# Transformer forward pass using fp32 products split into two float32r parts

A Trainium2 kernel in Tile, and a series of changes to it. Each change is traced through the code, then its result is given.

The kernel streams weight chunks from `A["w"]` into staging tiles and splits each 1024-column unit into `hi` (a rounded float32r copy on ScalarE) and `lo` (the remainder, subtracted on VectorE). `take` advances `self.pos` by one per 128-column block and calls `split_to` a few units ahead, while `fm` and `tm` issue the matmuls that accumulate `hi` and `lo` products in PSUM. Generators handed to `spawn` carry the work other than the weight matmuls (norms, attention heads, FFN gates), and `tick` resumes each one once `self.pos` has reached its due position. `run` wraps everything in `self.tc.manual_schedule()`, so the issue order is the order in which the code and its ticks run, and tracked tile accesses supply the semaphores. In `ffn_layer` each of 22 up-projection units passes through `gate`, which scales by `self.r` unless the unit's input was already normalised, applies a three-tap convolution from a padded `ub` buffer, and writes the split gated product for the down projection.

## The inputs

The reference program's inputs, by name, type and shape:

~~~text
x: float32 [1, 256, 1024]
rel_bias: float32 [32, 16]
attn_norm: float32 [4, 1024]
ffn_norm: float32 [4, 1024]
w_o: float32 [4, 1024, 1024]
da_w_qkv: float32 [2, 1024, 3072]
da_lambda: float32 [2, 4, 64]
da_subln: float32 [2, 128]
sb_w_qkv: float32 [1, 1024, 3072]
sw_w_qkv: float32 [1, 1024, 1536]
sw_sinks: float32 [1, 16]
ffn_w_up: float32 [4, 1024, 5504]
ffn_conv_w: float32 [4, 3, 5504]
ffn_conv_b: float32 [4, 5504]
ffn_w_down: float32 [4, 2752, 1024]
final_norm: float32 [1024]
mem_2: float32 [1, 256, 1024]
ffn1_pre_g_2: float32 [1, 1024]
ffn1_w_gate_2: float32 [1, 1024, 2816]
ffn1_w_up_2: float32 [1, 1024, 2816]
ffn1_w_down_2: float32 [1, 2816, 1024]
ffn1_post_g_2: float32 [1, 1024]
mix_pre_g_2: float32 [1, 1024]
w_in_2: float32 [1, 1024, 2048]
pool_w_2: float32 [1, 4, 128, 128]
pool_scale_2: float32 [1, 512]
w_out_2: float32 [1, 1024, 1024]
mix_post_g_2: float32 [1, 1024]
xa_pre_g_2: float32 [1, 1024]
mem_g_2: float32 [1, 1024]
xa_wq_2: float32 [1, 1024, 1024]
xa_wkv_2: float32 [1, 1024, 2048]
xa_wo_2: float32 [1, 1024, 1024]
xa_post_g_2: float32 [1, 1024]
ffn2_pre_g_2: float32 [1, 1024]
ffn2_w_gate_2: float32 [1, 1024, 2816]
ffn2_w_up_2: float32 [1, 1024, 2816]
ffn2_w_down_2: float32 [1, 2816, 1024]
ffn2_post_g_2: float32 [1, 1024]
~~~

## The kernel

This version passes the check below. Parts that the changes do not touch are left out, as marked.

~~~python
import math
from contextlib import ExitStack, contextmanager
import numpy as np
import concourse.bacc as bacc
import concourse.bass as bass
import concourse.tile as tile
from concourse import bass_utils, mybir
F32 = mybir.dt.float32
F32R = mybir.dt.float32r
AF = mybir.ActivationFunctionType
OP = mybir.AluOpType
AX = mybir.AxisListType
PSUM = bass.MemoryType.PSUM
DRAM = bass.MemoryType.DRAM
P = 128
T = 256
D = 1024
KT = 8
DEPTH = 4
D_FF = 2752
D_FF2 = 2816
NEG = -1e30
EPS = 1e-6
N_UNITS = 564
N_CHUNKS = N_UNITS // 2
PLAN = [
# ... lines 27 to 34 left out
MIX_PLAN = dict(steps=(7, 13, 9, 7, 19, 1), last=(6, 17, 9, 10, 2, 7), norm="VVVV")
R_WAIT = (0, 4)
AHEAD = (3, 4, 4, 4)
XA_STEPS = (0, 13, 3, 6)
PACE = dict(mix=13, xa=8, ffn2=3)
NORM_AT = (24, 12, 16, 11)
V_AT = (6, 5, 4, 6)
POST_AT = (4, 3)
LAG = (9, 7, 8, 9)
WARM = 12
G1 = 2
SWITCH = 5
DIRECT_LAG = 7
GAINS = (
    ["attn_norm%d" % i for i in range(DEPTH)] + ["ffn_norm%d" % i for i in range(DEPTH)]
    + ["final_norm", "ffn1_pre_g_2", "ffn1_post_g_2", "mix_pre_g_2", "mix_post_g_2", "xa_pre_g_2",
       "mem_g_2", "xa_post_g_2", "ffn2_pre_g_2", "ffn2_post_g_2"]
)
GAIN_COL = {n: KT * i for i, n in enumerate(GAINS)}
SUBLN_COL = KT * len(GAINS)
PSCALE_COL = SUBLN_COL + 2
SINK_COL = PSCALE_COL + 4
CONV_COL = SINK_COL + 32
N_UP = 43
N_VEC = CONV_COL + DEPTH * 4 * N_UP
SW_HEADS = []
for _p in range(2):
    for _r in range(4):
        SW_HEADS.append((8 * _p + _r, 8 * _p + 4 + _r))
def up_cols(i):
    if i < 21:
        return [np.arange(128 * i, 128 * i + 128), np.arange(D_FF + 128 * i, D_FF + 128 * i + 128)]
    a = np.arange(128 * 21, D_FF)
    return [np.concatenate([a, D_FF + a])]
def t5_bucket(dist):
    d = np.maximum(dist, 0)
    large = 16 + (np.log(np.maximum(d, 1).astype(np.float32) / 16) / math.log(8.0) * 16).astype(np.int32)
    return np.where(d < 16, d, np.minimum(large, 31))
class Act:
    def __init__(self, hl, stacked=None):
        self.hl, self.h, self.l, self.done, self.stacked = hl, hl[:, 0], hl[:, 1], set(), stacked
class Net:
    def __init__(self, tc, ctx, A):
# ... lines 78 to 82 left out
        pool = lambda n, b, **k: ctx.enter_context(tc.tile_pool(name=n, bufs=b, **k))
# ... lines 84 to 86 left out
        self.wsp = pool("wsp", 5)
        self.tmp = pool("tmp", 2)
        self.pu = pool("pu", 3, space=PSUM)
        self.psd = pool("psd", 5, space=PSUM)
        self.dram = pool("dram", 1, space=DRAM)
        self.rec = []
        self.pos = 0
        self.n_dma = 0
        self.n_split = 0
        self.chunks = {}
        self.wunits = {}
        self.AHEAD = 3
        self.acc = {}
        self.summed = {}
        self.late = None
        self.bt_bufs = 3
        self.lag = LAG[0]
        self.v_at = 5
    def dma_to(self, c):
        while self.n_dma <= min(c, N_CHUNKS - 1):
            i = self.n_dma
            t = self.stage.tile([P, 2048], F32, tag="stage", name="stage")
            if i == 0:
                for q in range(4):
                    qs = slice(q * 512, q * 512 + 512)
                    self.nc.sync.dma_start(out=t[:, qs], in_=self.A["w"][i, :, qs])
                    if q == 2:
                        j = 2 * q
                        self.nc.sync.dma_start(out=self.x[:, j:j + 2], in_=self.A["xT"][:, j:j + 2])
            else:
                n = 2 if i == 1 else 1
                for q in range(n):
                    qs = slice(q * 2048 // n, (q + 1) * 2048 // n)
                    self.nc.sync.dma_start(out=t[:, qs], in_=self.A["w"][i, :, qs])
                    if i == 1 and q == 0:
                        self.nc.sync.dma_start(out=self.x[:, 6:8], in_=self.A["xT"][:, 6:8])
            self.chunks[i] = t
            self.n_dma += 1
    def split_to(self, u):
        while self.n_split <= min(u, N_UNITS - 1):
            self.dma_to(self.n_split // 2 + 3)
            gen = self.split_next(1024, self.lag)
            self.spawn(gen, next(gen))
    def split_next(self, step, lag=0):
        nc = self.nc
        i = self.n_split
        src = self.chunks[i // 2][:, (i % 2) * 1024:(i % 2) * 1024 + 1024]
        hi = self.wsp.tile([P, 1024], F32R, tag="whi", name="whi")
        lo = self.wsp.tile([P, 1024], F32R, tag="wlo", name="wlo")
        self.wunits[i] = (hi, lo)
        self.n_split += 1
        for o in range(0, 1024, step):
            s = slice(o, o + step)
            nc.scalar.activation(hi[:, s], src[:, s], AF.Copy)
            if lag:
                yield lag
            nc.vector.tensor_tensor(lo[:, s], src[:, s], hi[:, s].bitcast(F32), OP.subtract)
            yield 0
    def take(self, n=1):
        u, o = divmod(self.pos, 8)
        assert o + n <= 8
        if o <= 4 < o + n or o == 4:
            self.split_to(u + self.AHEAD)
            self.wunits.pop(u - 1, None)
        self.pos += n
        hi, lo = self.wunits[u]
        return hi[:, o * 128:(o + n) * 128], lo[:, o * 128:(o + n) * 128]
    def wblock(self, name, idx, rows, cols):
        self.rec.append((name, idx, rows, cols))
        return self.take(1)
    def mm(self, out, lhsT, rhs, start, stop):
        self.nc.tensor.matmul(out, lhsT, rhs, start=start, stop=stop, skip_group_check=True)
    def fm(self, specs, act, kts, first=True, last=True, rows=None, wide=False):
        ah, al = act.h, act.l
        for kt in kts:
            rw = rows[kt] if rows is not None else np.arange(128 * kt, 128 * kt + 128)
            while kt not in act.done:
                self.tick(act)
            for out, name, idx, cols, clear in specs:
                hi, lo = self.wblock(name, idx, rw, cols)
                start, stop = first and clear and kt == kts[0], last and kt == kts[-1]
                if wide:
                    if kt == act.stacked:
                        self.mm(out[:, 0], hi, ah[:, kt], start, False)
                        self.mm(out[:, 0], lo, al[:, kt], False, stop)
                    else:
                        self.mm(out, hi, act.hl[:, :, kt], start, False)
                        self.mm(out[:, 0], lo, ah[:, kt], False, stop)
                else:
                    self.mm(out, hi, ah[:, kt], start, False)
                    self.mm(out, hi, al[:, kt], False, False)
                    self.mm(out, lo, ah[:, kt], False, stop)
                self.tick()
    def tm(self, outs, name, idx, cols, act):
        ah, al = act.h, act.l
        n = len(cols) // 128
        shared = n == 2
        for kt in range(KT):
            rw = np.arange(128 * kt, 128 * kt + 128)
            for i in range(n):
                self.rec.append((name, idx, rw, cols[128 * i:128 * i + 128]))
            hi, lo = self.take(n)
            for t in range(2):
                ts = slice(128 * t, 128 * t + 128)
                self.mm(outs[t], ah[:, kt, ts], hi, kt == 0 and not (shared and t), False)
                self.mm(outs[t], al[:, kt, ts], hi, False, False)
                self.mm(outs[t], ah[:, kt, ts], lo, False, kt == KT - 1)
            self.tick()
    def spawn(self, gen, delay=0, act=None):
        self.side.append([self.pos + delay, gen, act])
    def tick(self, force=False):
        for item in list(self.side):
            if item in self.side and (force is True or item[0] <= self.pos or force and item[2] is force):
                try:
                    item[0] = self.pos + next(item[1])
                except StopIteration:
                    self.side.remove(item)
    def drain(self):
        while self.side:
            self.tick(True)
    def ubank(self):
        return self.pu.tile([P, 512], F32, tag="u", name="u")
    def sbank(self):
        return self.psd.tile([P, 512], F32, tag="s", name="s")
    def gain(self, name, j):
        c = GAIN_COL[name] + j
        return self.vec[:, c:c + 1]
    def pin(self):
        self.nc.scalar.preload_act_table_set("natural_log_exp_and_others")
    def zero(self, out):
        rows, n = out.shape[0], out.shape[-1]
        src = self.ones[P - rows:, 0:1].to_broadcast([rows, n])
        self.nc.scalar.activation(out, src, AF.Copy, scale=0.0)
    def exp_ln(self, out, in_, func, **kw):
        self.nc.scalar.activation(out, in_, func, **kw)
    def silu(self, out, in_):
        self.nc.scalar.activation(out, in_, AF.Silu)
    def new_act(self, tag="xt", pool=None):
        pool = pool or self.res
        return Act(pool.tile([P, 2, KT, T], F32R, tag=tag, name=tag))
    def scaled_split(self, act, j, src, gcol):
        nc = self.nc
        h, l = act.h, act.l
        act.done.add(j)
        nc.scalar.activation(h[:, j], src, AF.Copy, scale=gcol)
        nc.vector.scalar_tensor_tensor(l[:, j], src, gcol, h[:, j].bitcast(F32), op0=OP.mult, op1=OP.subtract)
    def sumsq(self, j, src, n=KT, scale=None, key="ss", late=False):
        nc = self.nc
        kw = {} if scale is None else {"scale": scale}
        if j == 0:
            self.acc[key] = self.tmp.tile([P, T], F32, tag="acc" + key, name="acc" + key, bufs=1)
            nc.scalar.activation(self.acc[key], src, AF.Square, **kw)
            return lambda: None
        sq = self.tmp.tile([P, T], F32, tag="sq", name="sq")
# ... lines 241 to 245 left out
        def add():
            nc.vector.tensor_tensor(self.acc[key], self.acc[key], sq, OP.add)
            self.summed[key] = j + 1
        return add
    def ones_sum(self, acc):
        ps = self.sbank()
        self.mm(ps[:, :T], self.ones, acc, True, self.late is None)
        if self.late is not None:
            self.mm(ps[:, :T], self.ones, self.late, False, True)
            self.late = None
        return ps[:, :T]
    def rsqrt_of(self, out, src, scale):
        nc = self.nc
        ln = self.tmp.tile([P, T], F32, tag="ln", name="ln", bufs=1)[:, 0:out.shape[-1]]
        self.exp_ln(ln, src, AF.Ln, scale=scale, bias=self.eps)
        self.exp_ln(out, ln, AF.Exp, scale=-0.5)
    def norm_r(self, key="ss"):
        r = self.tmp.tile([P, T], F32, tag="r", name="r")
        if key == "direct":
            self.rsqrt_of(r, self.total, 1.0 / D)
            return r
        assert self.summed.pop(key) == KT
        self.rsqrt_of(r, self.ones_sum(self.acc[key]), 1.0 / D)
        return r
    def start_norm(self, f=None, tok=False, delay=10, wait=0):
        self.r = self.rq = self.rtok = None
        def gen():
            while self.summed.get("ss") != KT:
                yield 1
            yield wait
            self.r = self.norm_r()
            if f is not None:
                self.rq = self.tmp.tile([P, T], F32, tag="rq", name="rq", bufs=1)
                self.nc.scalar.activation(self.rq, self.r, AF.Copy, scale=f)
            yield 8
            if tok:
                self.rtok = self.tok_r(self.r)
        self.spawn(gen(), delay)
    def start_direct(self):
        self.r = None
        def gen():
            while self.total is None:
                yield 1
            self.r = self.norm_r("direct")
        self.spawn(gen(), 8)
    def tok_r(self, r):
        ps = self.sbank()
        for t in range(2):
            self.nc.tensor.transpose(ps[:, 128 * t:128 * t + 128], r[:, 128 * t:128 * t + 128], self.ident)
        rt = self.tmp.tile([P, 2], F32, tag="rtok", name="rtok")
        self.nc.vector.tensor_copy(rt, ps[:, 0:T].rearrange("p (t c) -> p t c", t=2)[:, :, 0])
        return rt
# ... lines 298 to 301 left out
        def low():
            nc.vector.scalar_tensor_tensor(act.l[:, j], src, gcol, act.h[:, j].bitcast(F32), op0=OP.mult,
                                           op1=OP.subtract)
            act.done.add(j)
            add()
            yield 0
# ... lines 308 to 312 left out
        def step(cs, i):
            self.fm([(at(c), name, idx, cols[c], c % 2 == 0) for c in cs], act, order[i:i + 1], i == 0, i == KT - 1,
                    rows=rows)
# ... lines 316 to 327 left out
    def residual_evac(self, act, g):
        def evac(c, ps):
            self.nc.vector.tensor_tensor(self.x[:, c], self.x[:, c], ps, OP.add)
            self.feed(act, c, g)
        return evac
    def copy(self, e, out, in_):
        if e == "A":
            self.nc.scalar.activation(out, in_, AF.Copy)
        else:
            self.nc.vector.tensor_copy(out, in_)
    def q_parts(self, pool, ps):
        q = self.scaled(pool, ps, self.rq, "q", 2)
        plan = self.plan
        qs = pool.tile([P, 2, T], F32R, tag="qs", name="qs")
        def gen():
            self.copy(plan["q_hi"], qs, q.unsqueeze(1).to_broadcast([P, 2, T]))
            yield plan["q"][1]
            for j in range(2):
                own, other = slice(64 * j, 64 * j + 64), slice(64 - 64 * j, 128 - 64 * j)
                nc = self.nc
                nc.vector.tensor_tensor(qs[other, j], q[own], qs[own, j].bitcast(F32), OP.subtract)
            self.made[id(qs)] = qs
        self.spawn(gen(), plan["q"][0])
        return qs
    def k_parts(self, pool, ps, tag="", bufs=2):
        k = self.scaled(pool, ps, self.r, "k", 2)
        plan = self.plan
        ks = pool.tile([P, 2, T], F32R, tag="ks" + tag, name="ks" + tag, bufs=bufs)
        kl = self.klow[self.n_klow % len(self.klow)]
        self.n_klow += 1
        def gen():
            self.copy(plan["k_hi"], ks, k.unsqueeze(1).to_broadcast([P, 2, T]))
            yield plan["k"][1]
            for j in range(2):
                own, other = slice(64 * j, 64 * j + 64), slice(64 - 64 * j, 128 - 64 * j)
                self.nc.vector.tensor_tensor(kl[own, j], k[own], ks[own, j].bitcast(F32), OP.subtract)
                self.copy(plan["k_lo"][j], ks[other, j], ks[own, j])
            self.made[id(ks)] = ks
        self.spawn(gen(), plan["k"][0])
        return ks, kl
    def parts_made(self, q, k):
        while id(q) not in self.made or id(k[0]) not in self.made:
            yield 1
    def head_product(self, out, j, q, queries, k, keys, keys_first=False):
        own = slice(64 * j, 64 * j + 64)
        if isinstance(k, tuple):
# ... lines 374 to 381 left out
    def scores(self, pool, qT, kT, khalf, bt, init):
        nc = self.nc
        s = pool.tile([P, 2, 384], F32, tag="s", name="s")
        mx = pool.tile([P, 4], F32, tag="mx", name="mx")
# ... lines 386 to 396 left out
        nm = pool.tile([P, 4], F32, tag="nm", name="nm")
        sm = pool.tile([P, 4], F32, tag="sm", name="sm")
# ... lines 399 to 406 left out
    def transposed(self, pool, a, ps):
        for i, o in ((0, 0), (1, 128), (2, 256)):
            self.nc.tensor.transpose(ps[:, o:o + 128], a[:, o:o + 128], self.ident)
    def load_bias(self, pool, kind, chans):
        bt = pool.tile([P, 2, 256], F32, tag="bt", name="bt", bufs=self.bt_bufs)
# ... lines 412 to 419 left out
    def da_head(self, pool, oT, h, slot, q, k, vget):
# ... lines 421 to 428 left out
        rs = pool.tile([P, 4], F32, tag="rs", name="rs")
        nc.vector.reciprocal(rs, sm)
        nc.vector.tensor_scalar(rs[:, 2:4], rs[:, 2:4], self.nlam[:, slot:slot + 1], None, op0=OP.mult)
        a = pool.tile([P, 384], F32, tag="a", name="a")
# ... lines 433 to 441 left out
        aT = pool.tile([P, 384], F32, tag="aT", name="aT")
# ... lines 443 to 451 left out
        sq = pool.tile([P, T], F32, tag="osq", name="osq")
# ... lines 453 to 457 left out
        ro = pool.tile([P, T], F32, tag="ro", name="ro")
        self.rsqrt_of(ro, ss, 1.0 / 128)
        yield steps[7]
        f = pool.tile([P, T], F32, tag="of", name="of")
# ... lines 462 to 467 left out
    def sb_block(self, pool, oT, b, q, k, vget):
        nc = self.nc
        steps = self.plan["last" if b == 7 else "steps"][1:]
        zm = pool.tile([P, 2, 384], F32, tag="s", name="zm")
        e = pool.tile([P, 2, 384], F32, tag="e", name="e")
        sp = pool.tile([P, 2, 384], F32, tag="sp", name="sp")
        sh = pool.tile([P, 2, 384], F32R, tag="sh", name="sh")
        sl = pool.tile([P, 2, 384], F32R, tag="sl", name="sl")
# ... lines 476 to 491 left out
        aT = pool.tile([P, 2, 384], F32, tag="aT2", name="aT2")
# ... lines 493 to 517 left out
    def sm_block(self, pool, oT, b, q, k, vget, sinks, nxt, last):
# ... lines 519 to 529 left out
        if sinks is not None:
            es = pool.tile([P, 4], F32, tag="es", name="es")
# ... lines 532 to 536 left out
        rs = pool.tile([P, 4], F32, tag="rs", name="rs")
# ... lines 538 to 547 left out
        aT = pool.tile([P, 2, 384], F32, tag="aT2", name="aT2")
# ... lines 549 to 558 left out
    def scaled(self, pool, ps, r, tag, bufs=4):
        t = pool.tile([P, T], F32, tag=tag, name=tag, bufs=bufs)
        self.scaled_ins = self.nc.vector.tensor_tensor(t, ps, r, OP.mult).ins
        return t
    def v_unit(self, vs, i, pool, name, idx, c0, xt, bufs=2):
# ... lines 564 to 566 left out
        v = pool.tile([P, 2, 256], F32, tag="v", name="v", bufs=bufs)
        for t in range(2):
            self.nc.scalar.activation(v[:, t], outs[t], AF.Copy, scale=self.rtok[:, t:t + 1])
        def ready():
            vs[i] = v
            yield 0
        self.spawn(ready(), self.v_at)
    def wide_unit(self, bank, name, idx, cols, act, kts=tuple(range(KT)), rows=None):
        out = bank.rearrange("p (a t) -> p a t", a=2)
        self.fm([(out, name, idx, cols, True)], act, kts, rows=rows, wide=True)
        return out
    def unit(self, name, idx, cols, act, kts=tuple(range(KT)), rows=None):
        u = self.ubank()
        self.fm([(u[:, :T], name, idx, cols, True)], act, kts, rows=rows)
        return u[:, :T]
    def units(self, name, idx, cols, act, kts=tuple(range(KT)), rows=None):
        us = [self.ubank()[:, :T] for _ in cols]
        self.fm([(u, name, idx, c, True) for u, c in zip(us, cols)], act, kts, rows=rows)
        return us
    def attn_layer(self, layer, xt):
# ... lines 587 to 592 left out
        with ExitStack() as st:
            pool = st.enter_context(self.tc.tile_pool(name="attn%d" % layer, bufs=2))
            oT = self.new_act("o", st.enter_context(self.tc.tile_pool(name="attno%d" % layer, bufs=1)))
            name = ("da_w_qkv", "sb_w_qkv", "sw_w_qkv")[mixer]
            blk = lambda c: np.arange(c, c + 128)
            self.start_norm(0.125, True, NORM_AT[layer])
            if layer == 0:
                self.spawn(self.small_constants(), 30)
            vs = {}
            rows = None
            if mixer == 2:
                self.bts = {b: self.load_bias(pool, 1, SW_HEADS[b]) for b in range(2)}
                vget = lambda b: vs.get(0) and (vs[0], 128 * (b // 4))
                def nxt(b):
                    if b + 2 < 8:
                        self.bts[b + 2] = self.load_bias(pool, 1, SW_HEADS[b + 2])
                def block(b, ps):
                    q = self.q_parts(pool, ps)
                    sk = self.vec[:, SINK_COL + 4 * b:SINK_COL + 4 * b + 4]
                    plan = self.plan["last" if b == 7 else "steps"]
                    self.spawn(self.sm_block(pool, oT, b, q, kk[b // 4], vget, sk, nxt, b == 7), plan[0], oT)
                rows = [np.concatenate([np.arange(64 * h, 64 * h + 64) for h in SW_HEADS[b]]) for b in range(8)]
                k0, k1, q0 = self.units(name, slot, [blk(D), blk(D + 128), rows[0]], xt)
                kk = [self.k_parts(pool, k, str(i), 1) for i, k in enumerate((k0, k1))]
                block(0, q0)
                self.v_unit(vs, 0, pool, name, slot, D + 256, xt)
                for b in range(1, 8):
                    block(b, self.unit(name, slot, rows[b], xt))
            else:
                vget = lambda h: vs.get(h // 2) and (vs[h // 2], 128 * (h % 2))
                if layer == 0:
                    self.bts = {}
                    self.spawn(self.bias_tables(pool), 2)
                    banks = [self.ubank(), self.ubank()]
                    self.tm(banks, name, slot, np.arange(2 * D, 2 * D + 512), xt)
                    def first_v():
                        v = pool.tile([P, 2, 512], F32, tag="v0", name="v0", bufs=1)
                        for t in range(2):
                            nc.scalar.activation(v[:, t], banks[t], AF.Copy, scale=self.rtok[:, t:t + 1])
                        vs.update({i: v[:, :, 256 * i:256 * i + 256] for i in range(2)})
                        yield 0
                    self.spawn(first_v(), 11)
                elif mixer == 0:
                    self.bts = {h: self.load_bias(pool, 0, (2 * h, 2 * h + 1)) for h in range(2)}
                for h in range(8):
                    cols = [blk(128 * h), blk(D + 128 * h)]
                    if h == 0 and layer == 0:
                        b = self.ubank()
                        q, k = b[:, :T], b[:, T:]
                        self.fm([(q, name, slot, cols[0], True), (k, name, slot, cols[1], False)], xt, range(KT))
                        q, k = self.q_parts(pool, q), self.k_parts(pool, k)
                    elif h == 0:
# ... lines 645 to 649 left out
                    head = self.da_head(pool, oT, h, slot, q, k, vget) if mixer == 0 else self.sb_block(
                        pool, oT, h, q, k, vget)
                    self.spawn(head, self.plan["last" if h == 7 else "steps"][0], oT)
                    if h // 2 not in vs and h in (0, 2, 4, 7):
                        self.v_unit(vs, h // 2, pool, name, slot, 2 * D + 128 * (h // 2 * 2), xt, 3)
            xf = self.new_act()
            self.out_proj("w_o", layer, oT, rows, self.residual_evac(xf, "ffn_norm%d" % layer))
        return xf
    def ffn_layer(self, layer, xf, nxt):
        nc = self.nc
        name = "ffn_w_up"
        cv = lambda i, part, tap: self.vec[:, CONV_COL + ((layer * 4 + tap) * N_UP + 2 * i + part):][:, 0:1]
        with ExitStack() as st:
            pool = st.enter_context(self.tc.tile_pool(name="ffn%d" % layer, bufs=2))
            gp = st.enter_context(self.tc.tile_pool(name="ffng%d" % layer, bufs=1))
            ga = Act(gp.tile([P, 2, 22, T], F32R, tag="ghl", name="ghl"), 21)
            gh, gl = ga.h, ga.l
            gz = gl[:, 21]
            self.zero(gz[64:])
            ub = [gp.tile([P, 2, 258], F32, tag="ub%d" % i, name="ub%d" % i) for i in range(3)]
            for t in ub:
                nc.gpsimd.memset(t[:, :, 0:2], 0.0)
            self.lag = 6
            self.AHEAD = 4
            self.start_norm(delay=27)
            order = [0, 21] + list(range(1, 21))
            lead = [up_cols(0), up_cols(21)]
            bank = lambda p: (self.sbank() if p else self.ubank()).rearrange("p (a t) -> p a t", a=2)
            def gate(n, i, outs, normed):
                np_ = len(up_cols(i))
                m = P if np_ == 2 else 64
                u = ub[n % 3]
                for p, o in enumerate(outs):
                    nc.scalar.activation(u[:, p, 2:258], o[:, 1], AF.Copy)
                yield G1
                for p, o in enumerate(outs):
                    nc.vector.tensor_tensor(u[:, p, 2:258], o[:, 0], u[:, p, 2:258], OP.add)
                if not normed:
                    while self.r is None:
                        yield 1
                    nc.vector.tensor_tensor(u[:, 0:np_, 2:258], u[:, 0:np_, 2:258],
                                            self.r.unsqueeze(1).to_broadcast([P, np_, T]), OP.mult)
                yield 2
                y = pool.tile([P, 2, T], F32, tag="y", name="y")
                for p in range(np_):
                    nc.scalar.activation(y[:, p], u[:, p, 2:258], AF.Identity, scale=cv(i, p, 2), bias=cv(i, p, 3))
                def taps(tap):
                    for p in range(np_):
                        nc.vector.scalar_tensor_tensor(y[:, p], u[:, p, tap:tap + T], cv(i, p, tap), y[:, p],
                                                       op0=OP.mult, op1=OP.add)
                yield 2
                taps(1)
                taps(0)
                yield 1
                gs = pool.tile([P, T], F32, tag="gs", name="gs")
                self.silu(gs[:m], y[:m, 0])
                yield 4
                g = pool.tile([P, T], F32, tag="g", name="g")
                if np_ == 2:
                    nc.vector.tensor_tensor(g, gs, y[:, 1], OP.mult)
                else:
                    nc.scalar.activation(g[:64], y[64:128, 0], AF.Copy)
                    nc.vector.tensor_tensor(g[:64], gs[:64], g[:64], OP.mult)
                nc.scalar.activation(gh[:m, i], g[:m], AF.Copy)
                if np_ == 1:
                    nc.scalar.activation(gz[:64], g[:64], AF.Copy)
                if n == 21:
                    self.pin()
                yield 4
                low = gl[:, i] if np_ == 2 else gh[64:, i]
                nc.vector.tensor_tensor(low, g[:m], gh[:m, i].bitcast(F32), OP.subtract)
                ga.done.add(i)
            def start(n, i, outs, delay=0, normed=False):
                gen = gate(n, i, outs, normed)
                self.spawn(gen, delay or next(gen), ga)
            def normed_input(kt):
                xr, g = self.tmp.tile([P, T], F32, tag=("rq", "rr")[kt % 2], name="xr", bufs=1), self.gain("ffn_norm%d" % layer, kt)
                nc.vector.tensor_tensor(xr, self.x[:, kt], self.r, OP.mult)
                yield 0
                nc.scalar.activation(xf.h[:, kt], xr, AF.Copy, scale=g)
                yield 1
                nc.vector.scalar_tensor_tensor(xf.l[:, kt], xr, g, xf.h[:, kt].bitcast(F32), op0=OP.mult,
                                               op1=OP.subtract)
                xf.done.add(kt)
            first = [[bank(p) for p in range(len(parts))] for parts in lead]
            self.fm([(o, name, layer, cols, True) for outs, parts in zip(first, lead) for o, cols in zip(outs, parts)],
                    xf, range(KT), wide=True)
            for n, i in enumerate(order):
                if n >= 2:
                    outs = [bank(p) for p in range(2)]
                    normed = n > SWITCH
                    for p, (o, cols) in enumerate(zip(outs, up_cols(i))):
                        for kt in range(KT):
                            self.fm([(o, name, layer, cols, True)], xf, [kt], kt == 0, kt == KT - 1, wide=True)
                            if n == SWITCH and p == 1:
                                xf.done.discard(kt)
                                self.spawn(normed_input(kt), 0, xf)
                    start(n, i, outs, normed=normed)
                else:
                    start(n, i, first[n], 8 * n)
            xn = self.new_act()
            rows = [np.arange(128 * kt, 128 * kt + 128) for kt in range(21)]
            rows.append(np.tile(np.arange(128 * 21, D_FF), 2))
            def after(c, ps):
                for n in range(2):
                    nc.vector.tensor_tensor(self.x[:, c], self.x[:, c], ps[:, n], OP.add)
                nxt(xn, c)
            self.down("ffn_w_down", layer, ga, order, after, rows)
            self.lag = 4
        return xn
    def down(self, name, idx, act, order, after, rows=None):
        cols = [np.arange(128 * c, 128 * c + 128) for c in range(KT)]
        outs = [self.ubank().rearrange("p (a t) -> p a t", a=2) for _ in range(2)]
        self.fm([(out, name, idx, c, True) for out, c in zip(outs, cols)], act, order, rows=rows, wide=True)
        for c in range(2):
            after(c, outs[c])
        for c in range(2, KT):
            after(c, self.wide_unit(self.ubank(), name, idx, cols[c], act, order, rows))
    def swiglu(self, tag, xt, rget, down):
        nc = self.nc
        with ExitStack() as st:
            pool = st.enter_context(self.tc.tile_pool(name=tag, bufs=2))
            gp = st.enter_context(self.tc.tile_pool(name=tag + "g", bufs=1))
            ga = Act(gp.tile([P, 2, 22, T], F32R, tag="ghl", name="ghl"))
# ... lines 774 to 776 left out
            names = ["%s_%s_2" % (tag, w) for w in ("w_gate", "w_up")]
            blk = lambda i: np.arange(128 * i, 128 * i + 128)
            pair = lambda: [b.rearrange("p (a t) -> p a t", a=2) for b in (self.ubank(), self.sbank())]
            def gate(i, outs):
                u = pool.tile([P, 2, T], F32, tag="u", name="u")
                for p in range(2):
                    nc.scalar.activation(u[:, p], outs[p][:, 1], AF.Copy)
                yield 1
                for p in range(2):
                    nc.vector.tensor_tensor(u[:, p], outs[p][:, 0], u[:, p], OP.add)
                while self.r is None:
                    yield 1
                nc.vector.tensor_tensor(u, u, self.r.unsqueeze(1).to_broadcast([P, 2, T]), OP.mult)
                yield 3
                gs = pool.tile([P, T], F32, tag="gs", name="gs")
                self.silu(gs, u[:, 0])
                yield 3
                g = pool.tile([P, T], F32, tag="g", name="g")
                nc.vector.tensor_tensor(g, gs, u[:, 1], OP.mult)
                nc.scalar.activation(gh[:, i], g, AF.Copy)
                if i == 21:
                    self.pin()
                yield 3
                nc.vector.tensor_tensor(gl[:, i], g, gh[:, i].bitcast(F32), OP.subtract)
                ga.done.add(i)
            lead = [pair(), pair()]
            self.fm([(lead[i][p], names[p], 0, blk(i), True) for i in range(2) for p in range(2)], xt, range(KT),
                    wide=True)
            for i in range(22):
                if i < 2:
                    self.spawn(gate(i, lead[i]), 7 * i, ga)
                else:
                    outs = pair()
                    for p in range(2):
                        self.fm([(outs[p], names[p], 0, blk(i), True)], xt, range(KT), wide=True)
                    gen = gate(i, outs)
                    self.spawn(gen, next(gen), ga)
            down(ga)
            self.lag = 4
    def wide_evac(self, evac):
        def after(c, ps):
            t = self.tmp.tile([P, T], F32, tag="ln", name="ln", bufs=1)
            self.nc.scalar.activation(t, ps[:, 1], AF.Copy)
            self.nc.vector.tensor_tensor(t, ps[:, 0], t, OP.add)
            evac(c, t)
        return after
    def post_evac(self, gcol, late=False):
        def after(c, ps):
            add = self.sumsq(c, ps, key="post", late=late)
            self.nc.scalar.activation(self.f[:, c], ps, AF.Copy, scale=gcol(c))
            add()
        return after
    def post_apply(self, act, g, pace, direct=False):
        nc = self.nc
        if direct:
# ... lines 832 to 838 left out
        def apply(c):
            nc.vector.tensor_tensor(self.f[:, c], self.f[:, c], r, OP.mult)
            nc.vector.tensor_tensor(self.x[:, c], self.x[:, c], self.f[:, c], OP.add)
# ... lines 842 to 850 left out
    def direct_feed(self, act, c, g, total):
        nc = self.nc
        self.scaled_split(act, c, self.x[:, c], self.gain(g, c))
        sq = self.tmp.tile([P, T], F32, tag="sq", name="sq")
        nc.scalar.activation(sq, self.x[:, c], AF.Square)
        def add():
            self.mm(total, self.ones, sq, c == 0, c == KT - 1)
            if c == KT - 1:
                self.total = total
            yield 0
# ... lines 861 to 874 left out
    def finish(self, act, out):
        nc = self.nc
        y = self.x.rearrange("p c t -> p (c t)").rearrange("p (t d) -> p t d", t=2)
        ss = self.fp.tile([P, 2, 2], F32, tag="fss", name="fss")
        st = self.fp.tile([P, 2], F32, tag="fst", name="fst")
        ah, al = act.h, act.l
        name = "ffn2_w_down_2"
        def product(bank, t, kt, parts):
            hi, lo = parts
            ts = slice(128 * t, 128 * t + 128)
            self.mm(bank, ah[:, kt, ts], hi, kt == 0, False)
            self.mm(bank, al[:, kt, ts], hi, False, False)
            self.mm(bank, ah[:, kt, ts], lo, False, kt == 21)
        def evac(bank, t, h):
            sq = self.fp.tile([P, 512], F32, tag="fsq", name="fsq")
            nc.scalar.activation(sq, bank, AF.Square, accum_out=ss[:, t, h:h + 1])
            if h == 1:
                r = st[:, t:t + 1]
                nc.vector.tensor_tensor(r, ss[:, t, 0:1], ss[:, t, 1:2], OP.add)
                self.rsqrt_of(r, r, 1.0 / D)
            cs = slice(512 * h, 512 * h + 512)
            nc.vector.scalar_tensor_tensor(y[:, t, cs], bank, 0.5, self.grow[:, cs], op0=OP.mult, op1=OP.mult)
        def last(t):
            r = st[:, t:t + 1]
            a, x = y[:, t], self.xk[:, t]
            nc.scalar.activation(a[:, 0:256], a[:, 0:256], AF.Copy, scale=r)
            nc.gpsimd.tensor_tensor(a[:, 0:256], a[:, 0:256], x[:, 0:256], OP.add)
            for c0, c1 in ((256, 640), (640, 1024)):
                nc.vector.scalar_tensor_tensor(a[:, c0:c1], a[:, c0:c1], r, x[:, c0:c1], op0=OP.mult, op1=OP.add)
                nc.sync.dma_start(out=out[t, :, c0:c1], in_=a[:, c0:c1])
            (nc.scalar if t else nc.sync).dma_start(out=out[t, :, 0:256], in_=a[:, 0:256])
# ... lines 906 to 932 left out
                    def rmem():
                        self.rmem = self.norm_r("mem")
                        yield 6
                        self.rmtok = self.tok_r(self.rmem)
# ... lines 937 to 947 left out
    def pool_group(self, pool, oT, g, ps):
        nc = self.nc
        p = pool.tile([P, 272], F32, tag="pp", name="pp")
        nc.gpsimd.memset(p[:, 0:16], 0.0)
        nc.vector.tensor_tensor(p[:, 16:272], ps, self.r, OP.mult)
        ic = pool.tile([P, T], F32, tag="ic", name="ic", bufs=1)
# ... lines 954 to 956 left out
        for i in range(g + 1):
            sh = 1 << i
            dst = pool.tile([P, 272], F32, tag="ps%d" % (i % 2), name="ps%d" % (i % 2), bufs=1)
# ... lines 960 to 962 left out
        d = pool.tile([P, T], F32, tag="pd", name="pd", bufs=1)
# ... lines 964 to 976 left out
        def nxt(b):
            if b + 2 < 4:
                self.bts[b + 2] = self.load_bias(pool, "alibi", (2 * b + 4, 2 * b + 5))
# ... lines 980 to 994 left out
    def xa_head(self, pool, oT, h, q):
# ... lines 996 to 1001 left out
        mx = pool.tile([P, 4], F32, tag="mx", name="mx")
        sm = pool.tile([P, 4], F32, tag="sm", name="sm")
        rs = pool.tile([P, 4], F32, tag="rs", name="rs")
        s = pool.tile([P, 2, 256], F32, tag="s", name="s")
# ... lines 1006 to 1019 left out
        aT = pool.tile([P, 2, 256], F32, tag="aT2", name="aT2")
# ... lines 1021 to 1033 left out
    def xa(self, xt, pool, oT):
        blk = lambda n: np.arange(128 * n, 128 * n + 128)
        for h in range(4):
            ps = self.units("xa_wq_2", 0, [blk(2 * h), blk(2 * h + 1)], xt)
            q = [self.scaled(pool, p, self.rq, "q", 5) for p in ps]
            self.spawn(self.xa_head(pool, oT, h, q), XA_STEPS[0], oT)
    def prelude(self, small):
        nc, A, c = self.nc, self.A, self.const
        tile_ = lambda n, s, d=F32: c.tile(s, d, name=n)
        self.x = self.res.tile([P, KT, T], F32, name="x")
        self.vec = tile_("vec", [P, N_VEC])
        self.oh = small.tile([32, 400], F32, name="oh")
        self.mk = small.tile([16, 2, 384], F32, name="mk")
        self.rv = small.tile([16, 2, 384], F32, name="rv")
        self.lamt = small.tile([64, 4, 2], F32, name="lamt")
        self.lprod = small.tile([64, 4], F32, name="lprod")
        self.tri = small.tile([P, P], F32, name="tri")
# ... lines 1051 to 1088 left out
    def bias_rows(self, pb):
        nc = self.nc
        self.rows_d = self.dram.tile([2, 16, 384], F32, name="rows_d")
        self.bt_d = self.dram.tile([2, 16, P, 256], F32, name="bt_d")
        nc.vector.tensor_tensor(self.rv[:, 0], pb[:16, 0:384], self.mk[:, 0], OP.add)
        nc.sync.dma_start(out=self.rows_d[0], in_=self.rv[:, 0])
        self.dma_to(3)
        self.toeplitz(0, 0, 4)
    def bias_tables(self, pool):
        self.bts[0] = self.load_bias(pool, 0, (0, 1))
        yield 16
        self.bts[1] = self.load_bias(pool, 0, (2, 3))
        self.toeplitz(0, 4, 8)
        yield 24
        self.toeplitz(0, 8, 16)
    def window_rows(self):
        self.nc.vector.tensor_tensor(self.rv[:, 1], self.rv[:, 0], self.mk[:, 1], OP.add)
        self.nc.sync.dma_start(out=self.rows_d[1], in_=self.rv[:, 1])
        self.toeplitz(1, 0, 16)
    def toeplitz(self, n, c0, c1):
        first = self.rows_d[n, c0]
        src = bass.AP(tensor=first.tensor, offset=first.offset + 127, ap=[[384, c1 - c0], [-1, P], [1, 256]])
        self.nc.sync.dma_start(out=self.bt_d[n, c0:c1], in_=src)
    def small_constants(self):
# ... lines 1113 to 1118 left out
        ls = self.tmp.tile([P, 4], F32, tag="ls", name="ls", bufs=1)
# ... lines 1120 to 1142 left out
    def final_feed(self, act, j):
        x = self.x[:, j]
        self.scaled_split(act, j, x, self.gfin[:, j:j + 1])
        self.sumsq(j, x)()
        self.sumsq(j, x, scale=self.gain("final_norm", j), key="fin")()
    def start_final(self):
        self.r = None
        self.spawn(self.final_r(), 10)
    def final_r(self):
# ... lines 1152 to 1154 left out
        t = self.tmp.tile([P, T], F32, tag="fin", name="fin", bufs=1)
        nc.vector.tensor_tensor(t, ss, r, OP.mult)
        nc.vector.tensor_tensor(t, t, r, OP.mult)
        rr = self.tmp.tile([P, T], F32, tag="rr", name="rr", bufs=1)
# ... lines 1159 to 1165 left out
    def run(self, out):
        with self.tc.manual_schedule(), ExitStack() as low:
            pool = low.enter_context(self.tc.tile_pool(name="low", bufs=1))
            self.klow = [pool.tile([P, 2, T], F32R, name="klow%d" % i) for i in range(2)]
            self.n_klow = 0
            with self.tc.tile_pool(name="small", bufs=1) as small:
                xt = self.prelude(small)
                xf = self.attn_layer(0, xt)
            self.body(xf, out, low)
    def body(self, xf, out, low):
        nc = self.nc
        def nxt_of(layer):
            if layer + 1 < DEPTH:
                return lambda act, c: self.feed(act, c, "attn_norm%d" % (layer + 1))
            return self.final_feed
# ... lines 1181 to 1185 left out
        with ExitStack() as st:
            b2 = st.enter_context(self.tc.tile_pool(name="b2", bufs=1))
            self.f = b2.tile([P, KT, T], F32, name="f")
            mp = st.enter_context(self.tc.tile_pool(name="mt", bufs=1))
            self.mt = self.new_act("mt", mp)
            def load_mem():
                ms = {}
                for j in range(KT + 1):
                    if j < KT:
                        ms[j] = mp.tile([P, T], F32, tag="mem", name="mem", bufs=2)
# ... lines 1196 to 1206 left out
            with ExitStack() as s2:
                kv = s2.enter_context(self.tc.tile_pool(name="kv", bufs=1))
                self.mK = kv.tile([P, KT, T], F32, name="mK")
                self.mV = kv.tile([P, 2, D], F32, name="mV")
# ... lines 1211 to 1215 left out
                with self.tc.tile_pool(name="mix", bufs=2) as pool:
# ... lines 1217 to 1224 left out
                with self.tc.tile_pool(name="xa", bufs=2) as pool:
# ... lines 1226 to 1230 left out
            self.fp = st.enter_context(self.tc.tile_pool(name="fin", bufs=1))
            self.grow = self.fp.tile([P, D], F32, name="grow")
# ... lines 1233 to 1258 left out
def feature_major(a):
    return np.ascontiguousarray(a.reshape(T, KT, P).transpose(2, 1, 0))
def kernel(**inputs):
# ... lines 1262 to 1290 left out
    A = {}
    for n, a in arrays.items():
        A[n] = nc.dram_tensor(n, a.shape, F32, kind="ExternalInput").ap()
    A["w"] = nc.dram_tensor("w", (N_CHUNKS, P, 2048), F32, kind="ExternalInput").ap()
    out = nc.dram_tensor("out", (2, P, D), F32, kind="ExternalOutput").ap()
# ... lines 1296 to 1309 left out
~~~

## The check

Each version is built for the chip and then run in the instruction-level simulator with its race detector on. The run must end, and the outputs must be finite and agree with the reference within bounds. A version can fail by a data race (a PSUM bank conflict among them), a semaphore race, a deadlock, NaN or inf, wrong values, a read of memory that it has not written, or a refusal by the build. The simulator fills memory that was never written with NaN and refuses most reads of bytes that still belong to an earlier tile. Tile gives a tile its slot at its first write; tiles of one tag take their slots in the order in which the code first writes them, while other ready work may be reordered; a deadlock over slots is found when the kernel is built.

## Change 1, to the kernel above

~~~diff
--- before.py
+++ after.py
@@ -42,7 +42,6 @@
 POST_AT = (4, 3)
 LAG = (9, 7, 8, 9)
 WARM = 12
-G1 = 2
 SWITCH = 5
 DIRECT_LAG = 7
 GAINS = (
@@ -681,7 +680,7 @@
                 u = ub[n % 3]
                 for p, o in enumerate(outs):
                     nc.scalar.activation(u[:, p, 2:258], o[:, 1], AF.Copy)
-                yield G1
+                yield 1
                 for p, o in enumerate(outs):
                     nc.vector.tensor_tensor(u[:, p, 2:258], o[:, 0], u[:, p, 2:258], OP.add)
                 if not normed:
@@ -693,16 +692,17 @@
                 y = pool.tile([P, 2, T], F32, tag="y", name="y")
                 for p in range(np_):
                     nc.scalar.activation(y[:, p], u[:, p, 2:258], AF.Identity, scale=cv(i, p, 2), bias=cv(i, p, 3))
-                def taps(tap):
-                    for p in range(np_):
+                def taps(p):
+                    for tap in (1, 0):
                         nc.vector.scalar_tensor_tensor(y[:, p], u[:, p, tap:tap + T], cv(i, p, tap), y[:, p],
                                                        op0=OP.mult, op1=OP.add)
                 yield 2
-                taps(1)
                 taps(0)
                 yield 1
                 gs = pool.tile([P, T], F32, tag="gs", name="gs")
                 self.silu(gs[:m], y[:m, 0])
+                if np_ == 2:
+                    taps(1)
                 yield 4
                 g = pool.tile([P, T], F32, tag="g", name="g")
                 if np_ == 2:
@@ -723,7 +723,7 @@
                 gen = gate(n, i, outs, normed)
                 self.spawn(gen, delay or next(gen), ga)
             def normed_input(kt):
-                xr, g = self.tmp.tile([P, T], F32, tag=("rq", "rr")[kt % 2], name="xr", bufs=1), self.gain("ffn_norm%d" % layer, kt)
+                xr, g = self.tmp.tile([P, T], F32, tag="rq", name="rq", bufs=1), self.gain("ffn_norm%d" % layer, kt)
                 nc.vector.tensor_tensor(xr, self.x[:, kt], self.r, OP.mult)
                 yield 0
                 nc.scalar.activation(xf.h[:, kt], xr, AF.Copy, scale=g)
~~~

The change replaces `G1` with a yield of 1, regroups `taps` by part with `taps(1)` issued after the silu, and gives every `xr` in `normed_input` the tag "rq". Two things are to be checked: whether `y[:, 1]` holds both tap terms before `g` reads it, and whether each `xr` has its last read issued before the next `xr` of that tag is first written.

`taps(p)` now runs tap 1 and then tap 0 for one part. `taps(0)` stands before `self.silu(gs[:m], y[:m, 0])`. For `np_ == 2`, `taps(1)` follows the silu, and `g` reads `y[:, 1]` only after `yield 4`. The single-part unit has no part 1, so every part is complete when it is read.

`normed_input(kt)` is spawned with delay 0 at a position q. At q+1 it multiplies into `xr` and yields 0. At q+2 it issues the `xf.h` copy and yields 1, so its `xf.l` operation, the last read of `xr`, comes at q+3. `normed_input(kt + 1)` is spawned at q+1 and multiplies into its own `xr` at q+2.

Tag "rq" has `bufs=1`. `self.tc.manual_schedule()` keeps this order, and the Trainium skill's PSUM page states that VectorE's queue is strict FIFO. For `kt` 0 and 1, the second multiply waits for the only slot. That slot is freed by the first `xf.l` operation, which is queued on VectorE behind the second multiply. Neither can proceed.

Verdict: it deadlocks.

Result: the version deadlocked.

~~~text
DeadlockException: Deadlock detected!
Tile rq_2105 (needed by I-2106, InstTensorTensor from kernel.py::727) is waiting for a slot of tag 'rq' (without tag= or offset=, a tile's tag is its name) of pool 'tmp' (bufs=1); all of that tag's slots are held by rq_2100.
Tile stage_2198 (needed by I-2199, InstDMACopy from kernel.py::119) is waiting for a slot of tag 'stage' (without tag= or offset=, a tile's tag is its name) of pool 'stage' (bufs=4); all of that tag's slots are held by stage_1905, stage_1980, stage_2042, stage_2113.
If the tiles on a line above must be live at the same time, raise bufs= for their tag or give some of them another tag.
  line 1296, in kernel: with tile.TileContext(nc) as tc, ExitStack() as ctx:
~~~

## Change 2, to the kernel above

~~~diff
--- before.py
+++ after.py
@@ -42,8 +42,6 @@
 POST_AT = (4, 3)
 LAG = (9, 7, 8, 9)
 WARM = 12
-G1 = 2
-SWITCH = 5
 DIRECT_LAG = 7
 GAINS = (
     ["attn_norm%d" % i for i in range(DEPTH)] + ["ffn_norm%d" % i for i in range(DEPTH)]
@@ -93,6 +91,7 @@
         self.pos = 0
         self.n_dma = 0
         self.n_split = 0
+        self.low_by_dma = 0
         self.chunks = {}
         self.wunits = {}
         self.AHEAD = 3
@@ -130,11 +129,18 @@
     def split_next(self, step, lag=0):
         nc = self.nc
         i = self.n_split
-        src = self.chunks[i // 2][:, (i % 2) * 1024:(i % 2) * 1024 + 1024]
+        cols = slice((i % 2) * 1024, (i % 2) * 1024 + 1024)
+        src = self.chunks[i // 2][:, cols]
         hi = self.wsp.tile([P, 1024], F32R, tag="whi", name="whi")
         lo = self.wsp.tile([P, 1024], F32R, tag="wlo", name="wlo")
         self.wunits[i] = (hi, lo)
         self.n_split += 1
+        if self.low_by_dma and i % self.low_by_dma == 0:
+            nc.scalar.activation(lo, src, AF.Copy, scale=-1.0)
+            nc.gpsimd.dma_start(out=lo, in_=self.A["w"][i // 2, :, cols], accum_op=OP.add)
+            nc.scalar.activation(hi, src, AF.Copy)
+            yield 0
+            return
         for o in range(0, 1024, step):
             s = slice(o, o + step)
             nc.scalar.activation(hi[:, s], src[:, s], AF.Copy)
@@ -671,38 +677,39 @@
                 nc.gpsimd.memset(t[:, :, 0:2], 0.0)
             self.lag = 6
             self.AHEAD = 4
+            self.low_by_dma = 4
             self.start_norm(delay=27)
             order = [0, 21] + list(range(1, 21))
             lead = [up_cols(0), up_cols(21)]
             bank = lambda p: (self.sbank() if p else self.ubank()).rearrange("p (a t) -> p a t", a=2)
-            def gate(n, i, outs, normed):
+            def gate(n, i, outs):
                 np_ = len(up_cols(i))
                 m = P if np_ == 2 else 64
                 u = ub[n % 3]
                 for p, o in enumerate(outs):
                     nc.scalar.activation(u[:, p, 2:258], o[:, 1], AF.Copy)
-                yield G1
+                yield 1
                 for p, o in enumerate(outs):
                     nc.vector.tensor_tensor(u[:, p, 2:258], o[:, 0], u[:, p, 2:258], OP.add)
-                if not normed:
-                    while self.r is None:
-                        yield 1
-                    nc.vector.tensor_tensor(u[:, 0:np_, 2:258], u[:, 0:np_, 2:258],
-                                            self.r.unsqueeze(1).to_broadcast([P, np_, T]), OP.mult)
+                while self.r is None:
+                    yield 1
+                nc.vector.tensor_tensor(u[:, 0:np_, 2:258], u[:, 0:np_, 2:258],
+                                        self.r.unsqueeze(1).to_broadcast([P, np_, T]), OP.mult)
                 yield 2
                 y = pool.tile([P, 2, T], F32, tag="y", name="y")
                 for p in range(np_):
                     nc.scalar.activation(y[:, p], u[:, p, 2:258], AF.Identity, scale=cv(i, p, 2), bias=cv(i, p, 3))
-                def taps(tap):
-                    for p in range(np_):
+                def taps(p):
+                    for tap in (1, 0):
                         nc.vector.scalar_tensor_tensor(y[:, p], u[:, p, tap:tap + T], cv(i, p, tap), y[:, p],
                                                        op0=OP.mult, op1=OP.add)
                 yield 2
-                taps(1)
                 taps(0)
                 yield 1
                 gs = pool.tile([P, T], F32, tag="gs", name="gs")
                 self.silu(gs[:m], y[:m, 0])
+                if np_ == 2:
+                    taps(1)
                 yield 4
                 g = pool.tile([P, T], F32, tag="g", name="g")
                 if np_ == 2:
@@ -719,35 +726,22 @@
                 low = gl[:, i] if np_ == 2 else gh[64:, i]
                 nc.vector.tensor_tensor(low, g[:m], gh[:m, i].bitcast(F32), OP.subtract)
                 ga.done.add(i)
-            def start(n, i, outs, delay=0, normed=False):
-                gen = gate(n, i, outs, normed)
+            def start(n, i, outs, delay=0):
+                gen = gate(n, i, outs)
                 self.spawn(gen, delay or next(gen), ga)
-            def normed_input(kt):
-                xr, g = self.tmp.tile([P, T], F32, tag=("rq", "rr")[kt % 2], name="xr", bufs=1), self.gain("ffn_norm%d" % layer, kt)
-                nc.vector.tensor_tensor(xr, self.x[:, kt], self.r, OP.mult)
-                yield 0
-                nc.scalar.activation(xf.h[:, kt], xr, AF.Copy, scale=g)
-                yield 1
-                nc.vector.scalar_tensor_tensor(xf.l[:, kt], xr, g, xf.h[:, kt].bitcast(F32), op0=OP.mult,
-                                               op1=OP.subtract)
-                xf.done.add(kt)
             first = [[bank(p) for p in range(len(parts))] for parts in lead]
             self.fm([(o, name, layer, cols, True) for outs, parts in zip(first, lead) for o, cols in zip(outs, parts)],
                     xf, range(KT), wide=True)
             for n, i in enumerate(order):
                 if n >= 2:
                     outs = [bank(p) for p in range(2)]
-                    normed = n > SWITCH
-                    for p, (o, cols) in enumerate(zip(outs, up_cols(i))):
-                        for kt in range(KT):
-                            self.fm([(o, name, layer, cols, True)], xf, [kt], kt == 0, kt == KT - 1, wide=True)
-                            if n == SWITCH and p == 1:
-                                xf.done.discard(kt)
-                                self.spawn(normed_input(kt), 0, xf)
-                    start(n, i, outs, normed=normed)
+                    for o, cols in zip(outs, up_cols(i)):
+                        self.fm([(o, name, layer, cols, True)], xf, range(KT), wide=True)
+                    start(n, i, outs)
                 else:
                     start(n, i, first[n], 8 * n)
             xn = self.new_act()
+            self.low_by_dma = 0
             rows = [np.arange(128 * kt, 128 * kt + 128) for kt in range(21)]
             rows.append(np.tile(np.arange(128 * 21, D_FF), 2))
             def after(c, ps):
~~~

The change forms every fourth `lo` in the up-projection with a negated copy and an accumulating DMA, removes `normed_input`, and regroups `taps` by part. Two things are to be checked: whether the DMA from `A["w"]` into `lo` is accepted and leaves source minus `hi` before matmuls read it, and whether every unit's `u` is multiplied by `self.r` exactly once.

For every fourth unit, `nc.scalar.activation(lo, src, AF.Copy, scale=-1.0)` writes the rounded negative of the source, which is minus `hi`. The DMA then adds the same 1024 columns from `A["w"][i // 2, :, cols]`. The Trainium skill's DMA page ties accumulating and casting transfers to GpSimd, and the destination here is float32r; the issuer is `nc.gpsimd`. All three instructions precede `yield 0`, so `next(gen)` in `split_to` issues them at position 8u+4 for unit u+4, whose first matmul is taken at 8u+32. The copy, the DMA and the matmuls all access `lo`, so tracked dependencies order them by completion, and `lo` holds source minus `hi`.

Each of the 22 entries of `order` reaches `start` and one `gate`. The gate copies `o[:, 1]`, adds `o[:, 0]`, waits while `self.r is None`, and multiplies once. With `normed_input` gone, `xf` stays unnormalised throughout, so no unit gets a second factor. `taps(0)` and `taps(1)` complete both parts before `g` reads `y[:, 1]` four positions after the silu.

Verdict: it passes the check.

Result: the version passed the check.

## Change 3, on top of change 2

~~~diff
--- before.py
+++ after.py
@@ -129,8 +129,7 @@
     def split_next(self, step, lag=0):
         nc = self.nc
         i = self.n_split
-        cols = slice((i % 2) * 1024, (i % 2) * 1024 + 1024)
-        src = self.chunks[i // 2][:, cols]
+        src = self.chunks[i // 2][:, (i % 2) * 1024:(i % 2) * 1024 + 1024]
         hi = self.wsp.tile([P, 1024], F32R, tag="whi", name="whi")
         lo = self.wsp.tile([P, 1024], F32R, tag="wlo", name="wlo")
         self.wunits[i] = (hi, lo)
@@ -677,7 +676,6 @@
                 nc.gpsimd.memset(t[:, :, 0:2], 0.0)
             self.lag = 6
             self.AHEAD = 4
-            self.low_by_dma = 4
             self.start_norm(delay=27)
             order = [0, 21] + list(range(1, 21))
             lead = [up_cols(0), up_cols(21)]
~~~

The change deletes the assignment `self.low_by_dma = 4` and the local name `cols`, writing the slice inline, and keeps the accumulating-DMA branch in `split_next`. Two things are to be checked: whether every `lo` is written by the lagged subtract before a matmul reads it, and whether `self.low_by_dma` is zero at every call, so that the branch naming `cols` never executes.

In the version it starts from, only units split between the two `ffn_layer` assignments took the DMA branch; those now run the loop with `step` 1024, one trip. `take` calls `self.split_to(u + self.AHEAD)` at position 8u+4. With `self.AHEAD = 4` and `self.lag = 6`, unit u+4 gets its `hi` there, and its subtract into `lo` falls due at 8u+10. The first matmul on that unit is taken at 8u+32, 22 blocks later, and `fm` ticks after each block. The tracked write to `lo` orders the matmul after it. Units u to u+4 need five slots, and `self.wsp` has five.

The attribute was introduced with three assignments: `self.low_by_dma = 0` beside `self.n_split = 0`, the 4 removed here, and the 0 after `xn = self.new_act()`. Both that remain are zero. `if self.low_by_dma and i % self.low_by_dma == 0` stops at its first operand, so neither the modulo nor the name `cols` is evaluated. `src` carries the same slice inline.

Verdict: it passes the check.

Result: the version passed the check.

## Change 4, on top of change 3

~~~diff
--- before.py
+++ after.py
@@ -91,7 +91,6 @@
         self.pos = 0
         self.n_dma = 0
         self.n_split = 0
-        self.low_by_dma = 0
         self.chunks = {}
         self.wunits = {}
         self.AHEAD = 3
@@ -134,12 +133,6 @@
         lo = self.wsp.tile([P, 1024], F32R, tag="wlo", name="wlo")
         self.wunits[i] = (hi, lo)
         self.n_split += 1
-        if self.low_by_dma and i % self.low_by_dma == 0:
-            nc.scalar.activation(lo, src, AF.Copy, scale=-1.0)
-            nc.gpsimd.dma_start(out=lo, in_=self.A["w"][i // 2, :, cols], accum_op=OP.add)
-            nc.scalar.activation(hi, src, AF.Copy)
-            yield 0
-            return
         for o in range(0, 1024, step):
             s = slice(o, o + step)
             nc.scalar.activation(hi[:, s], src[:, s], AF.Copy)
@@ -679,20 +672,16 @@
             self.start_norm(delay=27)
             order = [0, 21] + list(range(1, 21))
             lead = [up_cols(0), up_cols(21)]
-            bank = lambda p: (self.sbank() if p else self.ubank()).rearrange("p (a t) -> p a t", a=2)
-            def gate(n, i, outs):
+            banks = [self.ubank(), self.ubank()]
+            def gate(n, i, bank):
                 np_ = len(up_cols(i))
                 m = P if np_ == 2 else 64
-                u = ub[n % 3]
-                for p, o in enumerate(outs):
-                    nc.scalar.activation(u[:, p, 2:258], o[:, 1], AF.Copy)
-                yield 1
-                for p, o in enumerate(outs):
-                    nc.vector.tensor_tensor(u[:, p, 2:258], o[:, 0], u[:, p, 2:258], OP.add)
                 while self.r is None:
                     yield 1
-                nc.vector.tensor_tensor(u[:, 0:np_, 2:258], u[:, 0:np_, 2:258],
-                                        self.r.unsqueeze(1).to_broadcast([P, np_, T]), OP.mult)
+                u = ub[n % 3]
+                nc.vector.tensor_tensor(
+                    u[:, 0:np_, 2:258], bank[:, 0:np_ * T].rearrange("p (a t) -> p a t", t=T),
+                    self.r.unsqueeze(1).to_broadcast([P, np_, T]), OP.mult)
                 yield 2
                 y = pool.tile([P, 2, T], F32, tag="y", name="y")
                 for p in range(np_):
@@ -702,6 +691,7 @@
                         nc.vector.scalar_tensor_tensor(y[:, p], u[:, p, tap:tap + T], cv(i, p, tap), y[:, p],
                                                        op0=OP.mult, op1=OP.add)
                 yield 2
+                taps(1)
                 taps(0)
                 yield 1
                 gs = pool.tile([P, T], F32, tag="gs", name="gs")
@@ -724,22 +714,20 @@
                 low = gl[:, i] if np_ == 2 else gh[64:, i]
                 nc.vector.tensor_tensor(low, g[:m], gh[:m, i].bitcast(F32), OP.subtract)
                 ga.done.add(i)
-            def start(n, i, outs, delay=0):
-                gen = gate(n, i, outs)
+            def start(n, i, bank, delay=0):
+                gen = gate(n, i, bank)
                 self.spawn(gen, delay or next(gen), ga)
-            first = [[bank(p) for p in range(len(parts))] for parts in lead]
-            self.fm([(o, name, layer, cols, True) for outs, parts in zip(first, lead) for o, cols in zip(outs, parts)],
-                    xf, range(KT), wide=True)
+            self.fm([(b[:, p * T:p * T + T], name, layer, cols, p == 0)
+                     for b, parts in zip(banks, lead) for p, cols in enumerate(parts)], xf, range(KT))
             for n, i in enumerate(order):
                 if n >= 2:
-                    outs = [bank(p) for p in range(2)]
-                    for o, cols in zip(outs, up_cols(i)):
-                        self.fm([(o, name, layer, cols, True)], xf, range(KT), wide=True)
-                    start(n, i, outs)
+                    bank = self.ubank()
+                    for p, cols in enumerate(up_cols(i)):
+                        self.fm([(bank[:, p * T:p * T + T], name, layer, cols, True)], xf, range(KT))
+                    start(n, i, bank)
                 else:
-                    start(n, i, first[n], 8 * n)
+                    start(n, i, banks[n], 8 * n)
             xn = self.new_act()
-            self.low_by_dma = 0
             rows = [np.arange(128 * kt, 128 * kt + 128) for kt in range(21)]
             rows.append(np.tile(np.arange(128 * 21, D_FF), 2))
             def after(c, ps):
~~~

The change removes the DMA branch, puts both parts of an up-projection unit in one `bank` with three matmuls per block, and adds a `taps(1)` call before `taps(0)`. Two things are to be checked: whether the start flags preserve both halves of each `bank`, and whether each required tap term enters `y[:, p]` exactly once, from written data, for either value of `np_`.

In the two-part lead bank, `p == 0` gives the clearing start to part 0 alone; part 1's first matmul finds its bits clear and overwrites. For `n >= 2`, all eight `kt` trips of part 0 end before part 1's start. The Trainium skill's PSUM page states that such a start clears `has_written` bits and not data, so part 0's sums stay. Both halves are kept.

`taps(p)` takes a part, and the new `taps(1)` runs whatever `np_` is. `order = [0, 21] + list(range(1, 21))` makes `n = 1` unit 21, with `np_` 1 and `u = ub[1]`. In layer 0 that buffer has had only columns 0 and 1 set by `memset`, and the multiply writes `u[:, 0:1, 2:258]`. Tap 1 of `taps(1)` reads `u[:, 1, 1:257]`, where 255 of 256 columns were never written by this tile.

Unit 21 never uses `y[:, 1]`, so a chip would not be harmed by that read alone. The retained `if np_ == 2:` call also doubles part 1's terms in 21 units, but values are compared only after the run, and the read stops it first.

Verdict: it reads memory that it has not written, or goes out of bounds.

Result: the version read memory that it had not written, or went out of bounds.

~~~text
RuntimeError: Attempt to read data for sbuf tensor ub1_1771 (id: 275) accessed memory that's potentially conflicting with
  - o_221 (line 224, 
~~~

## Change 5, on top of change 3

~~~diff
--- before.py
+++ after.py
@@ -91,7 +91,6 @@
         self.pos = 0
         self.n_dma = 0
         self.n_split = 0
-        self.low_by_dma = 0
         self.chunks = {}
         self.wunits = {}
         self.AHEAD = 3
@@ -134,12 +133,6 @@
         lo = self.wsp.tile([P, 1024], F32R, tag="wlo", name="wlo")
         self.wunits[i] = (hi, lo)
         self.n_split += 1
-        if self.low_by_dma and i % self.low_by_dma == 0:
-            nc.scalar.activation(lo, src, AF.Copy, scale=-1.0)
-            nc.gpsimd.dma_start(out=lo, in_=self.A["w"][i // 2, :, cols], accum_op=OP.add)
-            nc.scalar.activation(hi, src, AF.Copy)
-            yield 0
-            return
         for o in range(0, 1024, step):
             s = slice(o, o + step)
             nc.scalar.activation(hi[:, s], src[:, s], AF.Copy)
@@ -679,20 +672,16 @@
             self.start_norm(delay=27)
             order = [0, 21] + list(range(1, 21))
             lead = [up_cols(0), up_cols(21)]
-            bank = lambda p: (self.sbank() if p else self.ubank()).rearrange("p (a t) -> p a t", a=2)
-            def gate(n, i, outs):
+            banks = [self.ubank(), self.ubank()]
+            def gate(n, i, bank):
                 np_ = len(up_cols(i))
                 m = P if np_ == 2 else 64
-                u = ub[n % 3]
-                for p, o in enumerate(outs):
-                    nc.scalar.activation(u[:, p, 2:258], o[:, 1], AF.Copy)
-                yield 1
-                for p, o in enumerate(outs):
-                    nc.vector.tensor_tensor(u[:, p, 2:258], o[:, 0], u[:, p, 2:258], OP.add)
                 while self.r is None:
                     yield 1
-                nc.vector.tensor_tensor(u[:, 0:np_, 2:258], u[:, 0:np_, 2:258],
-                                        self.r.unsqueeze(1).to_broadcast([P, np_, T]), OP.mult)
+                u = ub[n % 3]
+                nc.vector.tensor_tensor(
+                    u[:, 0:np_, 2:258], bank[:, 0:np_ * T].rearrange("p (a t) -> p a t", t=T),
+                    self.r.unsqueeze(1).to_broadcast([P, np_, T]), OP.mult)
                 yield 2
                 y = pool.tile([P, 2, T], F32, tag="y", name="y")
                 for p in range(np_):
@@ -706,8 +695,6 @@
                 yield 1
                 gs = pool.tile([P, T], F32, tag="gs", name="gs")
                 self.silu(gs[:m], y[:m, 0])
-                if np_ == 2:
-                    taps(1)
                 yield 4
                 g = pool.tile([P, T], F32, tag="g", name="g")
                 if np_ == 2:
@@ -724,22 +711,20 @@
                 low = gl[:, i] if np_ == 2 else gh[64:, i]
                 nc.vector.tensor_tensor(low, g[:m], gh[:m, i].bitcast(F32), OP.subtract)
                 ga.done.add(i)
-            def start(n, i, outs, delay=0):
-                gen = gate(n, i, outs)
+            def start(n, i, bank, delay=0):
+                gen = gate(n, i, bank)
                 self.spawn(gen, delay or next(gen), ga)
-            first = [[bank(p) for p in range(len(parts))] for parts in lead]
-            self.fm([(o, name, layer, cols, True) for outs, parts in zip(first, lead) for o, cols in zip(outs, parts)],
-                    xf, range(KT), wide=True)
+            self.fm([(b[:, p * T:p * T + T], name, layer, cols, p == 0)
+                     for b, parts in zip(banks, lead) for p, cols in enumerate(parts)], xf, range(KT))
             for n, i in enumerate(order):
                 if n >= 2:
-                    outs = [bank(p) for p in range(2)]
-                    for o, cols in zip(outs, up_cols(i)):
-                        self.fm([(o, name, layer, cols, True)], xf, range(KT), wide=True)
-                    start(n, i, outs)
+                    bank = self.ubank()
+                    for p, cols in enumerate(up_cols(i)):
+                        self.fm([(bank[:, p * T:p * T + T], name, layer, cols, True)], xf, range(KT))
+                    start(n, i, bank)
                 else:
-                    start(n, i, first[n], 8 * n)
+                    start(n, i, banks[n], 8 * n)
             xn = self.new_act()
-            self.low_by_dma = 0
             rows = [np.arange(128 * kt, 128 * kt + 128) for kt in range(21)]
             rows.append(np.tile(np.arange(128 * 21, D_FF), 2))
             def after(c, ps):
~~~

The change removes the DMA branch, puts both parts of an up-projection unit in one `bank` with three matmuls per block, and drops the `taps(1)` call after the silu. Two things are to be checked: whether each part of `y` has received both of its tap terms before it is read, and whether the start flags preserve both halves of each `bank`.

In the version it starts from, `taps(p)` loops `for tap in (1, 0)` over a single part. `gate` called it as `taps(0)` before the silu and as `taps(1)` after it when `np_ == 2`. The second call is now deleted, and `taps(0)` touches only `y[:, 0]`. For part 1 the sole writer left is the `AF.Identity` activation, which gives tap 2 and the bias.

`nc.vector.tensor_tensor(g, gs, y[:, 1], OP.mult)` then reads `y[:, 1]` without the terms from `u[:, 1, 1:257]` and `u[:, 1, 0:256]`, the two earlier time steps. This happens in 21 of the 22 units; unit 21 packs its gate and up halves into part 0 and is complete. The buffer is written and finite, so nothing stops the run.

The banks are sound. In the lead, only `p == 0` clears, and part 1 overwrites on clear bits. Later, part 0's group is finished before part 1's start, which clears bits and leaves data. The fault is in the convolution: the gated products of every layer carry one tap of three on the up side, and the outputs are wrong.

Verdict: it gives wrong values.

Result: the version gave wrong values.

~~~text
output 0 (1, 256, 1024): relative error 6.670e-01 (under 2e-2 is asked for); farthest at (0, 89, 592): 1.6613903045654297 for -4.650327682495117
~~~

## Change 6, on top of change 2

~~~diff
--- before.py
+++ after.py
@@ -677,7 +677,6 @@
                 nc.gpsimd.memset(t[:, :, 0:2], 0.0)
             self.lag = 6
             self.AHEAD = 4
-            self.low_by_dma = 4
             self.start_norm(delay=27)
             order = [0, 21] + list(range(1, 21))
             lead = [up_cols(0), up_cols(21)]
~~~

The change deletes the assignment `self.low_by_dma = 4` in `ffn_layer`, leaving the accumulating-DMA branch and `cols` in `split_next`. Two things are to be checked: whether the up-projection's `lo` tiles are all written by the lagged subtract before matmuls read them, and whether `self.low_by_dma` has a defined value at every call of `split_next` that selects a correct path.

While `ffn_layer` runs its up-projection, `self.lag` is 6 and `self.AHEAD` is 4. A block at offset 4 of unit u makes `take` call `split_to(u + 4)` at position 8u+4. `split_next` issues the ScalarE copy into `hi` and yields 6, so `spawn` files the generator for 8u+10, where a tick issues the VectorE subtract into `lo`. The first block of unit u+4 is taken at 8u+32. Its matmul is therefore issued 22 blocks after the write, and the tracked access to `lo` makes it wait for completion. Five slots of `wlo` cover units u to u+4.

The attribute's assignments in the version it starts from are the 0 after `self.n_split = 0`, the 4 deleted here, and the 0 after `xn = self.new_act()`. The first runs when `Net` is built, before any split, so the name is always defined and always zero. `if self.low_by_dma and i % self.low_by_dma == 0` ends at its first operand without a modulo by zero. `cols` remains defined for `src`, and the copy-and-subtract path forms every unit.

Verdict: it passes the check.

Result: the version passed the check.
